# A change to a kernel

A Trainium2 kernel in Tile. Each change is traced through the code before it is run; then its result is given, and at the end why.

## The inputs

From the reference program:

~~~python
D_MODEL = 1024
BATCH = 1
SEQ = 512
DEPTH = 2
GRID_W = 64
CHUNK = 128
Q_BLOCK = 128
N_HEADS = 8
N_KV_HEADS = 2
HEAD_DIM = 64
GQA_GROUP = N_HEADS // N_KV_HEADS
ATTN_WIDTH = N_HEADS * HEAD_DIM
KV_WIDTH = N_KV_HEADS * HEAD_DIM
SG_HEADS = 8
SG_HEAD_DIM = 64
SG_WIDTH = SG_HEADS * SG_HEAD_DIM
MIX_WIDTH = ATTN_WIDTH + SG_WIDTH
IN_WIDTH = ATTN_WIDTH + 2 * KV_WIDTH + 2 * SG_WIDTH
D_FF = 2816
CONV_W = 3
ROPE_THETA = 10000.0
EPS = 1e-6
MIX_WIDTH_2 = D_MODEL
ATTN_HEAD_DIM = 64
ATTN_WIDTH_2 = MIX_WIDTH_2 // 4
ATTN_HEADS = ATTN_WIDTH_2 // ATTN_HEAD_DIM
DILATED_PATTERNS = ((128, 1), (512, 4), (2048, 16))
CONV_CH = MIX_WIDTH_2 // 4
CONV_WIDTH = 31
GDN_HEAD_DIM = 128
GDN_WIDTH = MIX_WIDTH_2 - ATTN_WIDTH_2 - CONV_CH
GDN_HEADS = GDN_WIDTH // GDN_HEAD_DIM
GDN_CONV_WIDTH = 4
GDN_CHUNK = 64
FFN_HIDDEN = ((8 * D_MODEL + 3 * 256 - 1) // (3 * 256)) * 256
IN_WIDTH_2 = sum(IN_SPLIT_SIZES)
RMS_EPS = 1e-6
LN_EPS = 1e-5
L2_EPS = 1e-6
def setup_inputs(seed=0):
    out = dict(first_inputs(seed))
    for name, value in second_inputs(seed + 1).items():
        if name != "x":
            out[name + "_2"] = value
    return out
def setup_inputs(seed=0):
    import zlib
    import numpy as np
    out = dict(_drawn_inputs(seed))
    spreads = {}
    factors = {}
    for name, (base, spread) in spreads.items():
        noise = np.random.default_rng([zlib.crc32(name.encode()), seed]).standard_normal(out[name].shape)
        drawn = base * np.exp(spread * noise) if base else spread * noise
        out[name] = jnp.asarray(drawn.astype(out[name].dtype))
    for name, factor in factors.items():
        out[name] = (out[name] * factor).astype(out[name].dtype)
    return out
~~~

## The kernel

This version passes the check below. Parts that the changes do not touch are left out, as marked.

~~~python
from contextlib import ExitStack
import numpy as np
import concourse.bass as bass
import concourse.tile as tile
from concourse import mybir
from concourse._compat import with_exitstack
F32 = mybir.dt.float32
F32R = mybir.dt.float32r
U8 = mybir.dt.uint8
AF = mybir.ActivationFunctionType
ALU = mybir.AluOpType
AX = mybir.AxisListType
# ... lines 13 to 18 left out
KF = 22
# ... lines 20 to 43 left out
class Driver:
# ... lines 45 to 53 left out
    def job(self, gen):
        self.jobs.append(gen)
    def _step_fg(self):
# ... lines 57 to 65 left out
        try:
            r = next(best[4])
        except StopIteration:
# ... lines 69 to 76 left out
    def _step_dense(self):
        n = 0
        while True:
# ... lines 80 to 88 left out
            try:
                r = next(j[1])
            except StopIteration:
# ... lines 92 to 110 left out
    K = Ctx()
    K.tc, K.nc, K.A, K.out = tc, tc.nc, A, out
    ep = lambda **kw: ctx.enter_context(tc.tile_pool(**kw))
    K.const = ep(name="const", bufs=1)
    K.xp = ep(name="xp", bufs=1)
    K.hp = ep(name="hp", bufs=16)
    K.wp = ep(name="wp", bufs=3)
    K.tp = ep(name="tp", bufs=2)
    K.np = ep(name="np", bufs=2)
    K.psd = ep(name="psd", bufs=3, space=PSUM)
    K.psm = ep(name="psm", bufs=5, space=PSUM)
    K.uid = 0
    K.drv = Driver()
    K.wlist, K.wraw, K.wsplit, K.wpos, K.wfree = [], [], [], 0, 0
    K.wkept, K.keep = set(), None
    K.pool = None
    return K
def tl(K, tag, bufs, dt=F32, n=512, pool=None):
    return (pool or K.pool).tile([128, n], dt, tag=tag, bufs=bufs, name=_nm(K, tag))
def x_slot(K, k, nm="x"):
    return K.xp.tile([128, 512], F32, tag=f"x{k}", name=_nm(K, nm))
def x_spill(K):
    for k in range(KD):
        K.nc.sync.dma_start(out=K.xd[k], in_=K.x[k])
def x_fill(K):
    K.x = [x_slot(K, k) for k in range(KD)]
    for k in range(KD):
        K.nc.sync.dma_start(out=K.x[k], in_=K.xd[k])
def h_tile(K, nm="h", dt=F32R):
    return K.hp.tile([128, 512], dt, tag="h", name=_nm(K, nm))
def tiny(K, n, tag="t", bufs=3):
    w = (n + 7) // 8 * 8
    return K.tp.tile([128, w], F32, tag=f"{tag}_{w}", bufs=bufs, name=_nm(K, tag))[:, :n]
# ... lines 144 to 146 left out
    return K.psd.tile([128, 512], F32, tag="d", name=_nm(K, "pd"))
def ps_m(K):
    return K.psm.tile([128, 512], F32, tag="m", name=_nm(K, "pm"))
# ... lines 150 to 162 left out
def plan_w(K, layers):
    A, W = K.A, K.wlist
    def add(src, n=1024):
# ... lines 166 to 168 left out
    for blk, i in layers:
        if blk == "1":
# ... lines 171 to 175 left out
            for t in range(KF):
                add(A["w_up"][i, t])
                add(A["w_up"][i, KF + t])
            for m in range(8):
                add(A["w_down"][i, m], KF * 128)
        else:
# ... lines 182 to 186 left out
            for t in range(KF):
                add(A["w_gate_2"][i, t])
                add(A["w_up_2"][i, t])
            for m in range(6):
                add(A["w_down_2"][i, m], KF * 128)
            for k0 in range(0, KF, 8):
                for m in (6, 7):
                    n = min(1024, KF * 128 - k0 * 128)
# ... lines 195 to 197 left out
def load_w(K):
    _, src, n = K.wlist[len(K.wraw)]
    raw = K.wp.tile([128, 1024], F32, tag="wr", bufs=2, name=_nm(K, "wr"))
    K.nc.sync.dma_start(out=raw[:, :n], in_=src)
    K.wraw.append(raw)
def w_ahead(K, upto, fine=False):
# ... lines 204 to 206 left out
    while len(K.wsplit) < min(upto, len(K.wlist)) and len(K.wsplit) < K.wfree + 3:
        j = len(K.wsplit)
        raw, n = K.wraw[j], K.wlist[j][2]
        if j in K.wkept:
            if K.keep is None:
                break
# ... lines 213 to 220 left out
            continue
        hi = K.wp.tile([128, 1024], F32R, tag="wh", name=_nm(K, "wh"))
        lo = K.wp.tile([128, 1024], F32R, tag="wl", name=_nm(K, "wl"))
        with K.tc.high_priority(offset=0 if fine else 300):
            if n == THIN:
                nc.gpsimd.memset(hi[:, 2 * n:2 * n + 64].bitcast(F32), 0.0)
                parts = hi[:, :2 * n].rearrange("p (k s m) -> p k s m", s=2, m=32)
                src = raw[:, :n].rearrange("p (k m) -> p k m", m=32)
                nc.scalar.copy(out=parts[:, :, 0, :], in_=src)
                nc.vector.tensor_tensor(parts[:, :, 1, :], src, parts[:, :, 0, :].bitcast(F32), ALU.subtract)
                lo = hi
            else:
                step = 512 if fine else n
                for c in range(0, n, step):
                    cs = slice(c, min(c + step, n))
                    nc.scalar.copy(out=hi[:, cs], in_=raw[:, cs])
                    nc.vector.tensor_tensor(lo[:, cs], raw[:, cs], hi[:, cs].bitcast(F32), ALU.subtract)
        K.wsplit.append((hi, lo))
def next_w(K, want):
    pos = K.wpos
    assert str(K.wlist[pos][0]) == str(want), (pos, K.wlist[pos][0], want)
    K.wpos += 1
    w_ahead(K, pos + 1)
    assert len(K.wsplit) > pos, "no room for weights"
    return K.wsplit[pos]
def done_w(K, n=1, fine=False):
    K.wfree += n
    w_ahead(K, K.wpos + n, fine)
def mm3(K, ps, hi, lo, k, xhi, xlo, start, stop):
    nc = K.nc
    if isinstance(hi, list):
        hi, lo, k = hi[k // 4], lo[k // 4], k % 4
    wh, wl = hi[:, k * 128:(k + 1) * 128], lo[:, k * 128:(k + 1) * 128]
    nc.tensor.matmul(ps, wh, xhi, start=start, stop=False)
    nc.tensor.matmul(ps, wh, xlo, start=False, stop=False)
    nc.tensor.matmul(ps, wl, xhi, start=False, stop=stop)
def job_parts(H):
    if not H.split_jobs:
        return [slice(0, 512)]
    H.split_jobs -= 1
    return HALF
def deliver(K, H, post, ps, opened):
    ok = lambda: H.rB is not None and (opened is None or opened())
    if ok():
        post(ps)
        return
    def g():
        yield ok
        post(ps)
        yield 0, 0
    K.drv.spawn(g(), -2)
def fed(H, p, k):
    return lambda: H.fed[p.stop > 256] > k
def thin_job(K, src, H, post, opened=None):
    def g():
        yield lambda: K.wpos - K.wfree <= 2
        ps = ps_d(K)
        w, _ = next_w(K, src)
        parts = job_parts(H)
        for p in parts:
            for k in range(KD):
                yield fed(H, p, k)
                wk = w[:, k * 64:k * 64 + 128]
                K.nc.tensor.matmul(ps[:, p], wk, H.hi[k][:, p], start=(k == 0), stop=False)
                K.nc.tensor.matmul(ps[:, p], wk, H.lo[k][:, p], start=False, stop=(k == KD - 1))
                if k == 1:
                    w_ahead(K, K.wpos + 1)
                yield 2 * MM / len(parts)
# ... lines 289 to 295 stand in the diff
        H.spare -= spare
        ps = ps_m(K) if spare else ps_d(K)
        hi, lo = next_w(K, src)
        parts = job_parts(H)
        for p in parts:
            for k in range(KD):
                yield fed(H, p, k)
                mm3(K, ps[:, p], hi, lo, k, H.hi[k][:, p], H.lo[k][:, p], k == 0, k == KD - 1)
                if k == 1:
                    w_ahead(K, K.wpos + 1)
                if k < KD - 1 or p is not parts[-1]:
                    yield 3 * MM / len(parts)
# ... lines 308 to 313 stand in the diff
        ps = ps_d(K)
        for k0 in range(0, KF, 8):
            hi, lo = next_w(K, src)
            for k in range(min(8, KF - k0)):
                mm3(K, ps, hi, lo, k, gh[k0 + k], gl[k0 + k], k0 + k == 0, k0 + k == KF - 1)
                if k == 1:
                    w_ahead(K, K.wpos + 1)
                yield 3 * MM
            done_w(K)
        post(ps)
    K.drv.job(g())
def last_pair(K, src, xh, xl, order, post, keep=None):
    n = len(order)
    def g():
        yield lambda: K.wpos - K.wfree <= 1
        ps = [[ps_m(K), ps_m(K)], [ps_d(K), ps_d(K)]]
        def mm(p, hv, j, w):
            hs, k = HALF[hv], order[p]
            mm3(K, ps[hv][j][:, :256], *w[j], p % 8 if n > 8 else k, xh[k][:, hs], xl[k][:, hs], p == 0, p == n - 1)
        ws = []
        if n > 8:
            w = [next_w(K, src(6)), next_w(K, src(7))]
            for p in range(8):
                for c in range(4):
                    mm(p, c // 2, c % 2, w)
                if p in (1, 3):
                    K.keep = keep
                    w_ahead(K, K.wpos + p // 2 + 1)
                    K.keep = None
                yield 6 * MM
            done_w(K, 2, True)
            ws.append([next_w(K, src(6)), next_w(K, src(7))])
        ws.append([next_w(K, src(6)), next_w(K, src(7))])
        p0 = 8 if n > 8 else 0
        for hv in range(2):
            for j in range(2):
                for p in range(p0, n):
                    yield lambda: xh[order[p]] is not None
                    mm(p, hv, j, ws[(p - p0) // 8])
                    yield 1.5 * MM
                yield lambda: post() is not None
                post().add_half(6 + j, ps[hv][j][:, :256], hv)
                if hv:
                    done_w(K, 1, True)
            post().stats(hv)
    K.drv.job(g())
def split_into(K, hi, lo, src, act=True):
    nc = K.nc
    if act:
        nc.scalar.copy(out=hi, in_=src)
    else:
        nc.gpsimd.tensor_scalar(hi, src, 1.0, 0.0, ALU.mult, ALU.add)
    nc.vector.tensor_tensor(lo, src, hi.bitcast(F32), ALU.subtract)
UP, DN = slice(0, 64), slice(64, 128)
def stack_q(K, sa, sb, src):
    nc = K.nc
    for s, own, other in ((sa, UP, DN), (sb, DN, UP)):
        nc.scalar.copy(out=s[own, :], in_=src[own, :])
        nc.vector.tensor_tensor(s[other, :], src[own, :], s[own, :].bitcast(F32), ALU.subtract)
def low_keys(K):
    lo = tl(K, "nsq", 2, F32R, pool=K.np), tl(K, "nsq", 2, F32R, pool=K.np)
    for t, other in zip(lo, (DN, UP)):
        K.nc.gpsimd.memset(t[other, :].bitcast(F32), 0.0)
    return lo
def stack_k(K, ka, kb, lo, src):
    nc = K.nc
    for s, l, own, other in ((ka, lo[0], UP, DN), (kb, lo[1], DN, UP)):
        nc.scalar.copy(out=s[own, :], in_=src[own, :])
        nc.scalar.copy(out=s[other, :], in_=src[own, :])
        nc.vector.tensor_tensor(l[own, :], src[own, :], s[own, :].bitcast(F32), ALU.subtract)
def tok_sums(K, acc, n=4, tag="ts"):
    v = tiny(K, n, tag)
    K.nc.vector.tensor_reduce(v, tok_transpose(K, acc).rearrange("p (a d) -> p a d", a=n), AX.X, ALU.add)
    return v
def rsqrt_of(K, src, n, scale, eps, tag):
    nc = K.nc
    v = tiny(K, n, tag + "v")
    nc.vector.tensor_scalar(v, src, scale, eps, ALU.mult, ALU.add)
    r = tiny(K, n, tag + "r")
    nc.gpsimd.tensor_tensor(r, v, K.mhalf.to_broadcast([128, n]), ALU.pow)
    return r
def bcast_cols(K, r, sb=None):
    nc = K.nc
    ps = ps_m(K)
    for b in range(NB):
        nc.tensor.transpose(ps[:, b * 128:(b + 1) * 128], r[:, b:b + 1].to_broadcast([128, 128]), K.ident)
    if sb is not None:
        nc.scalar.copy(out=sb, in_=ps)
        return sb
    return ps
class Norm:
    def __init__(self, K, gcol):
        self.K, self.gcol = K, gcol
        self.hi, self.lo = [None] * KD, [None] * KD
        self.acc = None
        self.split_jobs = self.spare = 0
        self.rB = None
        self.fed = [0, 0]
    def feed_half(self, k, x, hv):
        K, nc = self.K, self.K.nc
        g = self.gcol[:, k:k + 1]
        hs = HALF[hv]
        if hv == 0:
            self.hi[k], self.lo[k] = h_tile(K, "hh"), h_tile(K, "hl")
        hi, lo = self.hi[k][:, hs], self.lo[k][:, hs]
        nc.scalar.activation(out=hi, in_=x[:, hs], func=AF.Identity, scale=g)
        nc.vector.scalar_tensor_tensor(lo, x[:, hs], g, hi.bitcast(F32), ALU.mult, ALU.subtract)
        self.fed[hv] = k + 1
    def square(self, k, x, sq):
        K, nc = self.K, self.K.nc
        if k == 0:
            self.acc = tl(K, "nacc", 1, pool=K.np)
            nc.scalar.activation(out=self.acc, in_=x, func=AF.Square)
            return
        nc.scalar.activation(out=sq, in_=x, func=AF.Square)
        (nc.vector if k == KD - 1 else nc.gpsimd).tensor_tensor(self.acc, self.acc, sq, ALU.add)
    def feed(self, k, x, last, squares=True):
        K, nc = self.K, self.K.nc
        g = self.gcol[:, k:k + 1]
        hi, lo = h_tile(K, "hh"), h_tile(K, "hl")
        nc.scalar.activation(out=hi, in_=x, func=AF.Identity, scale=g)
        nc.vector.scalar_tensor_tensor(lo, x, g, hi.bitcast(F32), ALU.mult, ALU.subtract)
        self.hi[k], self.lo[k] = hi, lo
        self.fed = [k + 1, k + 1]
        if not squares:
            return
        if self.acc is None:
            self.acc = tl(K, "nacc", 1, pool=K.np)
            nc.scalar.activation(out=self.acc, in_=x, func=AF.Square)
        else:
            sq = tl(K, "nsq", 2, pool=K.np)
            nc.scalar.activation(out=sq, in_=x, func=AF.Square)
            (nc.vector if last else nc.gpsimd).tensor_tensor(self.acc, self.acc, sq, ALU.add)
    def finish(self, then=None):
        K = self.K
        def g():
# ... lines 450 to 456 stand in the diff
                    yield 0, 800
            yield 0, 1500
            ps = tok_sums(K, self.acc)
            self.r = rsqrt_of(K, ps, NB, 1.0 / 1024, EPS, "norm")
            if then is not None:
                then()
            yield 436, 2400
            self.rB = bcast_cols(K, self.r, tl(K, "nrB", 1, pool=K.np))
            yield 436, 0
        K.drv.spawn(g(), -1)
def tok_transpose(K, src):
    ps = ps_m(K)
    for b in range(NB):
        K.nc.tensor.transpose(ps[:, b * 128:(b + 1) * 128], src[:, b * 128:(b + 1) * 128], K.ident)
    return ps
def rope(K, q, cos, sin, sh, a):
    nc = K.nc
    nc.vector.stream_shuffle(sh, q, SWAP16)
    nc.gpsimd.tensor_tensor(a, q, cos, ALU.mult)
    nc.vector.tensor_tensor(sh, sh, sin, ALU.mult)
    nc.vector.tensor_tensor(a, a, sh, ALU.add)
def block1_mix(K, i, H, F):
    nc, A, drv = K.nc, K.A, K.drv
    cols = K.cols1[i]
    col = lambda name, j=0, n=1: cols[:, C1[name] + j:C1[name] + j + n]
    w_in = A["w_in"][i]
    sgT = [tl(K, "sgT", 2), tl(K, "sgT", 2)]
    for j in range(2):
        K.side.dma_start(out=sgT[j], in_=A["sg_w"][i][:, j * 512:(j + 1) * 512])
    sgb = tl(K, "sgb", 1)
    for h in range(8):
        K.side.dma_start(out=sgb[(h % 2) * 64:(h % 2) * 64 + 64, (h // 2) * 128:(h // 2) * 128 + 128],
                            in_=A["sg_b"][i, h:h + 1, :].to_broadcast([64, 128]))
    rr2 = tiny(K, NB, "r2")
    H.finish(lambda: nc.vector.tensor_tensor(rr2, H.r, H.r, ALU.mult))
    b2 = lambda t: t.rearrange("p (b o) -> p b o", o=1).to_broadcast([128, NB, 2])
    h2 = lambda t: t.rearrange("p (b h) -> p b h", h=2)
    mh, ml = [None] * 8, [None] * 8
    st = Ctx()
    st.k = st.v = None
    st.acc_a = st.acc_s = None
    st.attn_done = 0
    st.flight = 0
    klo = low_keys(K)
    def qk_post(gcol, extra, then):
        def post(ps):
            sq = tl(K, "tmp", 5)
            nc.scalar.activation(out=sq, in_=ps, func=AF.Square)
            qg = tl(K, "qg", 1)
            nc.scalar.activation(out=qg, in_=ps, func=AF.Identity, scale=gcol)
            sh, rot = tl(K, "tmp", 5), tl(K, "ra", 1)
            def g():
                yield 0, 780
                pc = tok_sums(K, sq, 8)
                v = tiny(K, 8, "qv")
                nc.vector.tensor_tensor(h2(v), h2(pc), b2(rr2), ALU.mult)
                s = rsqrt_of(K, v, 8, extra / 64, extra * EPS, "q")
                s2 = tiny(K, 8, "qs")
                nc.gpsimd.tensor_tensor(h2(s2), h2(s), b2(H.r), ALU.mult)
                sx = tl(K, "tmp", 5)
                nc.scalar.copy(out=sx.rearrange("p (a d) -> p a d", d=64),
                               in_=s2.rearrange("p (a o) -> p a o", o=1).to_broadcast([128, 8, 64]))
                rope(K, qg, K.cos, K.sin, sh, rot)
                yield 436, 5200
                psb = tok_transpose(K, sx)
                nc.vector.tensor_tensor(rot, rot, psb, ALU.mult)
                start = then(rot)
                yield 436, 2600
                start()
# ... lines 526 to 533 left out
    def v_post(ps):
        vf = tl(K, "tmp", 5)
        nc.vector.tensor_tensor(vf, ps, H.rB, ALU.mult)
        def g():
            yield 0, 900
            pv = tok_transpose(K, vf)
            vt = tl(K, "vt", 1)
            nc.scalar.copy(out=vt, in_=pv)
            st.v = vt
        drv.spawn(g(), 1)
    def attn_chunk(c):
        def then(rot):
# ... lines 546 to 591 left out
            def normalize():
                rl = tiny(K, 8, "rl")
                nc.vector.reciprocal(rl, stc.l)
                sx = tl(K, "tmp", 5)
# ... lines 596 to 609 left out
        return then
    st.rB = {}
    def stats(which):
        acc = st.acc_a if which == "a" else st.acc_s
        def g():
            yield 0, 6000
            pc = tok_sums(K, acc)
            r = rsqrt_of(K, pc, NB, 1.0 / 512, EPS, "st" + which)
            yield 436, 3120
            st.rB[which] = bcast_cols(K, r, tl(K, "rB" + which, 1))
            yield 436, 0
        drv.spawn(g(), 0)
    def merged_split(idx, src, gcol):
# ... lines 623 to 630 left out
        else:
            sq = tl(K, "tmp", 5)
            nc.scalar.activation(out=sq, in_=src, func=AF.Square)
            nc.gpsimd.tensor_tensor(getattr(st, name), getattr(st, name), sq, ALU.add)
    vvb = [None] * 4
    st.vv = [False] * 4
    def vv_post(c):
        def post(ps):
            vv = tl(K, "pT", 5)
            nc.vector.tensor_tensor(vv, ps, H.rB, ALU.mult)
            nc.scalar.activation(out=vv, in_=vv, func=AF.Gelu_apprx_tanh)
            def g():
                yield 0, 7699
                pt = tok_transpose(K, vv)
                sq = tl(K, "tmp", 5)
                nc.scalar.activation(out=sq, in_=pt, func=AF.Square)
                ss = tiny(K, 8, "vss")
                d64 = lambda t: t.rearrange("p (a d) -> p a d", d=64)
                nc.vector.tensor_reduce(ss, d64(sq), AX.X, ALU.add)
                r = rsqrt_of(K, ss, 8, 1.0 / 64, EPS, "vv")
                vvb[c] = tl(K, "p", 6)
                nc.vector.tensor_tensor(d64(vvb[c]), d64(pt),
                                        r.rearrange("p (a o) -> p a o", o=1).to_broadcast([128, 8, 64]), ALU.mult)
                st.vv[c] = True
                yield 436, 0
            drv.spawn(g(), 1)
        return post
    st.sg_done = 0
    def u_post(c):
        def post(ps):
            u = tl(K, "pT", 5)
            nc.vector.tensor_tensor(u, ps, H.rB, ALU.mult)
            nc.scalar.activation(out=u, in_=u, func=AF.Gelu_apprx_tanh)
            def g():
                yield lambda: st.vv[c]
                yield 0, 6000
                pm = ps_m(K)
                for b in range(NB):
                    for j in range(2):
                        h = 2 * c + j
                        nc.tensor.matmul(pm[64 * j:64 * j + 64, b * 128:(b + 1) * 128],
                                         vvb[c][:, b * 128 + j * 64:b * 128 + j * 64 + 64],
                                         sgT[h // 4][:, (h % 4) * 128:(h % 4) * 128 + 128],
                                         start=True, stop=True)
                t = tl(K, "tmp", 5)
                nc.vector.scalar_tensor_tensor(r4(t), r4(pm), col("sgg", c),
                                               sgb[:, c * 128:(c + 1) * 128].rearrange(
                                                   "p (o d) -> p o d", o=1).to_broadcast([128, NB, 128]),
                                               ALU.mult, ALU.add)
                nc.vector.tensor_tensor(t, t, u, ALU.mult)
                merged_split(4 + c, t, col("sog", c))
                st.sg_done += 1
                if st.sg_done == 4:
                    stats("s")
                yield 1070, 0
            drv.spawn(g(), 1)
        return post
    for c in range(4):
        dense_job(K, w_in[10 + c], H, vv_post(c))
        dense_job(K, w_in[6 + c], H, u_post(c))
    dense_job(K, w_in[4], H, qk_post(col("kg"), 1.0, k_then))
    dense_job(K, w_in[5], H, v_post)
    for c in range(4):
        dense_job(K, w_in[c], H, qk_post(col("qg"), 64.0, attn_chunk(c)))
    def o_job(m, part, which):
        def g():
            ps = ps_m(K) if which == "a" and m == 3 else ps_d(K)
            hi, lo = next_w(K, A["w_o"][i, m])
            for k in range(4):
                yield lambda: mh[part + k] is not None
                mm3(K, ps, hi, lo, k, mh[part + k], ml[part + k], k == 0, k == 3)
                if k == 1:
                    w_ahead(K, K.wpos + 1)
                yield 3 * MM
            done_w(K)
            yield lambda: which in st.rB
            t = tl(K, "tmp", 5)
# ... lines 708 to 714 stand in the diff
    for part, which in ((4, "s"), (0, "a")):
        for m in range(8):
            o_job(m, part, which)
    drv.run()
def block1_ffn(K, i, F, Hn, gp, tp):
    nc, A, drv = K.nc, K.A, K.drv
    cols = K.cols1[i]
    col = lambda name, j=0, n=1: cols[:, C1[name] + j:C1[name] + j + n]
    F.finish()
    gh, gl = [None] * KF, [None] * KF
    part = {}
    def up_post(t, half):
        def post(ps):
            tt = t + half * KF
            h = tl(K, "fh", 2, pool=tp)
            nc.vector.tensor_tensor(h, ps, F.rB, ALU.mult)
            y = tl(K, f"fy{half}", 2, pool=tp)
            nc.scalar.activation(out=y, in_=h, func=AF.Identity, scale=col("cw1", tt), bias=col("cb", tt))
            nc.vector.scalar_tensor_tensor(y[:, 1:], h[:, :S - 1], col("cw0", tt), y[:, 1:], ALU.mult, ALU.add)
            nc.vector.scalar_tensor_tensor(y[:, :S - 1], h[:, 1:], col("cw2", tt), y[:, :S - 1],
                                           ALU.mult, ALU.add)
            if half == 0:
                nc.scalar.activation(out=y, in_=y, func=AF.Silu)
                part[t] = y
                return
            nc.gpsimd.tensor_tensor(y, y, part.pop(t), ALU.mult)
            gh[t], gl[t] = tl(K, "gh", KF, F32R, pool=gp), tl(K, "gl", KF, F32R, pool=gp)
# ... lines 742 to 749 stand in the diff
            if Hn is not None:
                Hn.feed(m, K.x[m], m == 7)
        return post
    drv.run()
    for m in range(8):
        down_job(K, A["w_down"][i, m], gh, gl, down_post(m))
    drv.run()
def tanh_silu2(K, th, y):
    nc = K.nc
    nc.scalar.activation(out=th, in_=y, func=AF.Tanh, scale=0.5)
    nc.vector.scalar_tensor_tensor(th, th, 1.0, y, ALU.add, ALU.mult)
def block2_mix(K, i, H, pre):
    nc, A, drv = K.nc, K.A, K.drv
    cols = K.cols2[i]
    col = lambda name, j=0, n=1: cols[:, C2[name] + j:C2[name] + j + n]
    w_in = A["w_in_2"][i]
    if pre is None:
        H.spare = 1
    x_spill(K)
    if pre is None:
        H.finish()
    mh, ml = [None] * 8, [None] * 8
    st = Ctx()
    st.ab = False
    hcol = lambda t, h: t.rearrange("p (b h o) -> p b h o", h=4, o=1)[:, :, h, :]
    bb4 = lambda ap: ap.to_broadcast([128, NB, 128])
    bb2 = lambda ap: ap.to_broadcast([128, 2, 128])
    rep2 = lambda t: bb2(t.rearrange("p (o t) -> p o t", o=1))
    keep = lambda tag, n=16: K.tp.tile([128, n], F32, tag=tag, bufs=1, name=_nm(K, tag))
    dwh = K.tp.tile([128, 64], F32, tag="dwh", bufs=1, name=_nm(K, "dwh"))
    nc.vector.tensor_scalar(dwh[:, :62], col("dw", 0, 62), 0.5, None, ALU.mult)
    onh = keep("onh")[:, 0:1]
    nc.vector.tensor_scalar(onh, col("onorm"), 0.5, None, ALU.mult)
    nc.scalar.activation(out=K.ea[i], in_=K.adt[i][:, 0:4], func=AF.Exp)
    hq, tot, egl, kdf = keep("hq", 64), keep("tot", 48), keep("egl", 32), keep("kdf")
    gneg, G, beta, eG = (hq[:, 16 * j:16 * j + 16] for j in range(4))
    GL = tot[:, 0:16]
    sl = [keep("sl0", 32), keep("sl1", 32)]
    swap = lambda t, c: t.rearrange("p (b c j) -> p b c j", c=2, j=64)[:, :, c, :]
    def ab_post(ps):
        ab, sw = tl(K, "z", 3), tl(K, "z", 3)
        nc.vector.tensor_tensor(ab[:64, :], ps, H.rB[:64, :], ALU.mult)
        for c in range(2):
            nc.scalar.copy(out=swap(sw[:64, :], c), in_=swap(ab[:64, :], 1 - c))
        def g():
            yield 0, 1900
            sab = tiny(K, 32, "sab", 1)
            pt3 = sab.rearrange("p (b c) -> p b c", c=8)
            pt = ps_m(K)
            for n, src in enumerate((ab, sw)):
                for b in range(NB):
                    nc.tensor.transpose(pt[:, n * 256 + b * 64:n * 256 + (b + 1) * 64],
                                        src[:64, b * 128:(b + 1) * 128], K.ident[:64, :64])
            for n in range(2):
                for b in range(NB):
                    nc.vector.tensor_reduce(
                        sab[:, b * 8:b * 8 + 8].rearrange("p (c two) -> p c two", two=2)[:, :, n],
                        pt[:, n * 256 + b * 64:n * 256 + (b + 1) * 64].rearrange(
                            "p (j c two) -> p two c j", j=2, two=2)[:, n, :4, :], AX.X, ALU.add)
            v3 = lambda t: t.rearrange("p (b h) -> p b h", h=4)
            o4 = lambda t: t.rearrange("p (o h) -> p o h", o=1).to_broadcast([128, NB, 4])
            ad, na, e, d, z, z2, p, sp = (tiny(K, 16, "ab", 8) for _ in range(8))
            nc.vector.tensor_tensor(v3(ad), pt3[:, :, 0:4], o4(K.adt[i][:, 4:8]), ALU.add)
            nc.scalar.activation(out=v3(beta), in_=pt3[:, :, 4:8], func=AF.Tanh, scale=0.5)
            nc.vector.tensor_scalar(beta, beta, 0.5, 0.5, ALU.mult, ALU.add)
            nc.vector.tensor_scalar(na, ad, -1.0, None, ALU.mult)
            nc.vector.tensor_tensor(na, na, ad, ALU.min)
# ... lines 817 to 869 left out
    def l2cols(pt, dst):
        sq = tl(K, "sq", 1)
        nc.scalar.activation(out=sq, in_=pt, func=AF.Square)
        nc.vector.tensor_reduce(dst, r4(sq), AX.X, ALU.add)
    CONV_LAT = 9000
    class Half:
        def __init__(self, hp):
            self.hp = hp
            self.knT, self.kg, self.kd, self.v, self.q = ([None, None] for _ in range(5))
# ... lines 879 to 890 left out
                def g():
                    yield 0, CONV_LAT
                    pt = tok_transpose(K, s2)
                    ss = tiny(K, 4, "kss")
                    l2cols(pt, ss)
                    rk = rsqrt_of(K, ss, 4, 1.0, 4e-6, "k")
                    kn = tl(K, "kn", 1)
                    nc.vector.tensor_tensor(r4(kn), r4(pt), bb4(rk.rearrange("p (b o) -> p b o", o=1)), ALU.mult)
                    yield 436, 6500
                    yield lambda: st.ab
                    pt2 = tok_transpose(K, kn)
                    self.knT[hl] = tl(K, "knT", 2)
                    nc.scalar.copy(out=self.knT[hl], in_=pt2)
                    self.kg[hl], self.kd[hl] = tl(K, "kg", 2), tl(K, "kd", 2)
                    nc.gpsimd.tensor_tensor(r4(self.kg[hl]), r4(kn), bb4(hcol(eG, h)), ALU.mult)
                    nc.gpsimd.tensor_tensor(r4(self.kd[hl]), r4(kn), bb4(hcol(kdf, h)), ALU.mult)
                    self.nk += 1
                    yield 436, 0
# ... lines 909 to 914 left out
                def g():
                    yield 0, CONV_LAT
                    pt = tok_transpose(K, self.q[hl])
                    l2cols(pt, self.sqq[:, 0:8].rearrange("p (b h o) -> p b h o", h=2, o=1)[:, :, hl, :])
                    self.nq += 1
                    if self.nq == 2:
                        v = tiny(K, 8, "sqv")
                        rq = self.rq
                        src = self.sqq[:, 0:8].rearrange("p (n c) -> p n c", c=2)
                        dst = v.rearrange("p (n c) -> p n c", c=2)
                        nc.vector.tensor_scalar(dst[:64], src[:64], 4e-6, None, ALU.add)
                        for c in range(2):
                            nc.vector.tensor_scalar(dst[64:, :, c], src[64:, :, 1 - c], 4e-6, None, ALU.add)
                        nc.gpsimd.tensor_tensor(rq[:, 0:8], v, K.mhalf.to_broadcast([128, 8]), ALU.pow)
                        nc.vector.tensor_scalar(rq[:, 0:8], rq[:, 0:8], 128.0 ** -0.5, None, ALU.mult)
                        nc.vector.tensor_tensor(rq[:, 8:16], rq[:, 0:8], rq[:, 0:8], ALU.mult)
                    yield 436, 0
# ... lines 932 to 937 left out
                def g():
                    yield 0, CONV_LAT
                    pt = tok_transpose(K, s2)
                    self.v[hl] = tl(K, "v_tok", 2)
                    nc.scalar.activation(out=self.v[hl], in_=pt, func=AF.Copy, scale=0.5)
                    self.nv += 1
                    yield 436, 0
                drv.spawn(g(), 2)
            return post
        def decays(self):
# ... lines 948 to 951 left out
            steps = tl(K, "sq", 1)
# ... lines 953 to 1031 left out
        def rec(self):
# ... lines 1033 to 1036 left out
            for b in range(NB):
# ... lines 1038 to 1087 left out
                sq = bt("osq", 1)
                nc.scalar.activation(out=sq, in_=o, func=AF.Square)
                ss = tiny(K, 2, "oss")
                nc.vector.tensor_reduce(ss, r2(sq), AX.X, ALU.add)
# ... lines 1092 to 1127 left out
    class Attn:
# ... lines 1129 to 1133 left out
        def qk_post(self, which):
            def post(ps):
# ... lines 1136 to 1138 left out
                rope(K, z, K.cos, K.sin, tl(K, "sq", 1), a)
                two = tl(K, "a" + which + "a", 1, F32R), tl(K, "a" + which + "b", 1, F32R)
                if which == "q":
                    stack_q(K, *two, a)
                    self.q = two
                else:
                    stack_k(K, *two, klo, a)
                    self.k = two
# ... lines 1147 to 1152 left out
            def g():
                yield 0, 900
                pv = tok_transpose(K, z)
                self.v = tl(K, "avt", 1)
                nc.scalar.copy(out=self.v, in_=pv)
                yield 436, 1950
                for qb in range(NB):
                    drv.spawn(self.unit(qb), 3)
# ... lines 1161 to 1236 left out
            def g():
                nc.scalar.activation(out=zt, in_=y, func=AF.Identity, scale=w(30), bias=col("dwb", c))
                for s in range(1, 31):
                    nc.vector.scalar_tensor_tensor(zt[:, s:], y[:, :S - s], w(30 - s), zt[:, s:],
                                                   ALU.mult, ALU.add)
                    if s % 2 == 0:
                        yield 0, 5500
                st.nc += 1
                if st.nc == 2:
                    drv.spawn(ln(), 3)
            drv.spawn(g(), 4)
        return post
    def ln():
# ... lines 1250 to 1254 left out
        acc = tl(K, "sq", 1)
        for c in range(2):
            nc.vector.tensor_tensor(zs[c], zs[c], pmu, ALU.subtract)
        nc.scalar.activation(out=acc, in_=zs[0], func=AF.Square)
        sq = tl(K, "cgt", 1)
        nc.scalar.activation(out=sq, in_=zs[1], func=AF.Square)
        yield 1700, 3800
        nc.vector.tensor_tensor(acc, acc, sq, ALU.add)
        pc = tok_sums(K, acc)
# ... lines 1264 to 1288 left out
    for what in ORDER2:
# ... lines 1290 to 1295 left out
        for t, post in zip(tiles2(what), posts):
            if pre is not None and len(posts2) <= PRE2:
                posts2.append(post)
            else:
                dense_job(K, w_in[t], H, post)
# ... lines 1301 to 1306 left out
    drv.job(in_done())
# ... lines 1308 to 1318 left out
    def out_job(m):
        def g():
            yield lambda: st.in_done
            ps = ps_d(K)
            hi, lo = next_w(K, A["w_out_2"][i, m])
            for n, k in enumerate(KORDER2):
                yield lambda k=k: mh[k] is not None
                mm3(K, ps, hi, lo, k, mh[k], ml[k], n == 0, n == KD - 1)
                if n in (1, 7):
                    (w_ahead(K, K.wpos + 1) if n == 1 else done_w(K))
                yield 3 * MM
            yield lambda: K.post is not None
            K.post.add(m, ps)
        drv.job(g())
    K.post = None
# ... lines 1334 to 1336 left out
    drv.run(fg_only=True)
class Post:
    def __init__(self, K, gcol, Nx, last_out):
        self.K, self.gcol, self.Nx, self.last_out = K, gcol, Nx, last_out
        self.ys, self.done = [None] * 8, [False, False]
        self.acc = tl(K, "pacc", 1)
# ... lines 1343 to 1345 left out
    def add(self, m, ps):
        K, nc = self.K, self.K.nc
        y = self.ys[m] = tl(K, "py", 6)
        nc.scalar.activation(out=y, in_=ps, func=AF.Identity, scale=self.gcol[:, m:m + 1])
        if m == 0:
            nc.scalar.activation(out=self.acc, in_=ps, func=AF.Square)
        else:
            sq = tl(K, "nsq", 2, pool=K.np)
            nc.scalar.activation(out=sq, in_=ps, func=AF.Square)
            nc.gpsimd.tensor_tensor(self.acc, self.acc, sq, ALU.add)
    def add_half(self, m, ps, hv):
        K, nc = self.K, self.K.nc
        hs = HALF[hv]
        sq = tl(K, "nsq", 2, pool=K.np)[:, :256]
        nc.scalar.activation(out=sq, in_=ps, func=AF.Square)
        nc.vector.tensor_tensor(self.acc[:, hs], self.acc[:, hs], sq, ALU.add)
# ... lines 1362 to 1370 left out
    def chain(self, hv):
        K, nc, Nx = self.K, self.K.nc, self.Nx
# ... lines 1373 to 1375 left out
        for b in range(2):
            nc.tensor.transpose(pt[:, b * 128:(b + 1) * 128], self.acc[:, hs][:, b * 128:(b + 1) * 128], K.ident)
# ... lines 1378 to 1407 left out
        if hv and Nx is not None:
            Nx.finish()
        self.finished = bool(hv)
        yield 0, 0
def ffn_jobs(K, i, F):
    nc, A = K.nc, K.A
    st = Ctx()
    st.gp = st.tp = None
    st.gh, st.gl = [None] * KF, [None] * KF
    part = {}
    def gate_post(t):
        def post(ps):
            z = tl(K, "fz", 2, pool=st.tp)
            nc.vector.tensor_tensor(z, ps, F.rB, ALU.mult)
            nc.scalar.activation(out=z, in_=z, func=AF.Silu)
            nc.gpsimd.tensor_tensor(z, z, F.rB, ALU.mult)
            part[t] = z
        return post
    def up_post(t):
        def post(ps):
            z = part.pop(t)
            nc.vector.tensor_tensor(z, ps, z, ALU.mult)
            st.gh[t], st.gl[t] = tl(K, "gh", KF, F32R, pool=st.gp), tl(K, "gl", KF, F32R, pool=st.gp)
            split_into(K, st.gh[t], st.gl[t], z)
        return post
    opened = lambda: st.tp is not None
    for t in range(KF):
        dense_job(K, A["w_gate_2"][i, t], F, gate_post(t), opened)
        dense_job(K, A["w_up_2"][i, t], F, up_post(t), opened)
    return st
PRE2 = 4
def pre_jobs(K, i, H):
    st = Ctx()
    st.posts = []
    opened = lambda: len(st.posts) > PRE2
    thin_job(K, K.A["w_ab_2"][i], H, lambda ps: st.posts[0](ps), opened)
    for n in range(PRE2):
        dense_job(K, K.A["w_in_2"][i, IN2[n]], H, lambda ps, n=n: st.posts[1 + n](ps), opened)
    return st
@with_exitstack
def build(ctx, tc, A, out, n1=2, n2=2):
    K = _setup(ctx, tc, A, out)
    nc, drv = K.nc, K.drv
    K.x = [x_slot(K, k) for k in range(KD)]
    dp = ctx.enter_context(tc.tile_pool(name="xd", bufs=1, space=bass.MemoryType.DRAM))
    K.xd = [dp.tile([128, 512], F32, tag=f"xd{k}", name=f"xd{k}") for k in range(KD)]
# ... lines 1454 to 1459 left out
        K.cols1 = [t[:, i * w1:(i + 1) * w1] for i in range(2)]
# ... lines 1461 to 1463 left out
        K.cols2 = [t[:, i * w2:(i + 1) * w2] for i in range(2)]
    def consts2():
        msk = K.const.tile([128, 640], U8, tag="msk", name="msk")
        for j, n in ((0, 512), (512, 128)):
            mf = tl(K, "nsq", 2, pool=K.np)[:, :n]
            nc.sync.dma_start(out=mf, in_=A["msk"][:, j:j + n])
            nc.scalar.copy(out=msk[:, j:j + n], in_=mf)
        K.pairs = msk[:, 0:64].rearrange("p (o d) -> p o d", o=1).to_broadcast([128, 8, 64])
        K.lvl = lambda lv, t: msk[:, 64 + 128 * lv + 64 * t:128 + 128 * lv + 64 * t].rearrange(
            "p (o d) -> p o d", o=1).to_broadcast([128, 8, 64])
        K.adt, K.ea = [], []
# ... lines 1475 to 1480 left out
        K.lnc = K.const.tile([128, 512], F32, tag="lnc", name="lnc")
# ... lines 1482 to 1489 left out
    K.ident, K.tri, K.same = (cst[:, j * 128:(j + 1) * 128] for j in range(3))
    K.mk, K.nstrict, K.tri64, K.id64 = (cst[:, 384 + j * 64:448 + j * 64] for j in range(4))
    K.ind = cst[:, 640:642]
    K.mhalf = cst[:, 642:643]
    K.mean256 = cst[:, 643:644].to_broadcast([128, 128])
    def load_rope(j):
        K.cos = K.const.tile([128, 512], F32, tag="cos", name=f"cos{j}")
        K.sin = K.const.tile([128, 512], F32, tag="sin", name=f"sin{j}")
        K.side.dma_start(out=K.cos, in_=A["rope"][:, (2 * j) * 512:(2 * j + 1) * 512])
        K.side.dma_start(out=K.sin, in_=A["rope"][:, (2 * j + 1) * 512:(2 * j + 2) * 512])
# ... lines 1500 to 1504 left out
    H = norm_of(layers[0])
    for k in range(KD):
        H.feed(k, K.x[k], k == KD - 1, not n1)
# ... lines 1508 to 1512 left out
    for n, (blk, i) in enumerate(layers):
        K.side = nc.scalar if n else nc.sync
# ... lines 1515 to 1521 left out
        if blk == "1":
            F = Norm(K, K.cols1[i][:, C1["fng"]:C1["fng"] + 8])
            F.spare = 2
            with pool(_nm(K, "mix")) as K.pool:
                same_place(K, K.pool)
                block1_mix(K, i, H, F)
            if n == 0 and n2:
                consts2()
            with pool(_nm(K, "ffg")) as gp, pool(_nm(K, "fft")) as tp:
                same_place(K, gp)
                block1_ffn(K, i, F, Hn, gp, tp)
# ... lines 1533 to 1535 left out
        else:
            cols = K.cols2[i]
            c8 = lambda name: cols[:, C2[name]:C2[name] + 8]
            F = Norm(K, c8("fpre"))
            with pool(_nm(K, "mix")) as K.pool:
                block2_mix(K, i, H, pre)
            with pool(_nm(K, "post")) as K.pool:
                P = K.post = Post(K, c8("apost"), F, False)
                x_fill(K)
                ffn = ffn_jobs(K, i, F)
                drv.run(until=lambda: P.finished)
            with pool(_nm(K, "ffg")) as gp:
                same_place(K, gp)
                with pool(_nm(K, "fft")) as tp:
                    ffn.gp, ffn.tp = gp, tp
                    drv.run()
                with pool(_nm(K, "post")) as K.pool:
                    P = Post(K, c8("fpost"), Hn, final)
                    for m in range(6):
                        down_job(K, A["w_down_2"][i, m], ffn.gh, ffn.gl, lambda ps, m=m: P.add(m, ps))
                    last_pair(K, lambda m: A["w_down_2"][i, m], ffn.gh, ffn.gl, range(KF), lambda: P,
                              lambda: [[tl(K, t, KF, F32R, pool=gp) for c in range(2)] for t in ("gh", "gl")])
                    pre = None if final else pre_jobs(K, layers[n + 1][1], Hn)
                    drv.run(until=lambda: P.finished)
        H = Hn
# ... lines 1561 to 1564 left out
    same = (p[:, None] // 64) == (p[None, :] // 64)
# ... lines 1566 to 1609 left out
def prepare(I):
    A = _consts()
    I = {k: np.asarray(v) for k, v in I.items()}
# ... lines 1613 to 1617 left out
    A["w_up"] = _tiles(I["w_up"])
# ... lines 1619 to 1636 left out
        A[n] = _tiles(I[n])
# ... lines 1638 to 1651 left out
    A = {k[3:-5]: nc.dram_tensor(k, a.shape, mybir.dt.from_np(a.dtype), kind="ExternalInput").ap()
         for k, a in arrays.items()}
# ... lines 1654 to 1659 left out
~~~

## The check

Each version is built for the chip and then run in the instruction-level simulator with its race detector on. The run must end, and the outputs must be finite and agree with the reference within bounds. A version can fail by a data race, a semaphore race, a deadlock, NaN or inf, wrong values, a read of memory that it has not written, or a refusal by the build. The simulator fills memory that was never written with NaN and refuses most reads of bytes that still belong to an earlier tile. Tile gives a tile its slot at its first write; tiles of one tag take their slots in the order in which the code first writes them, while other ready work may be reordered; a deadlock over slots is found when the kernel is built.

## Change 1, to the kernel above

~~~diff
--- before.py
+++ after.py
@@ -289,7 +289,7 @@
         done_w(K)
         deliver(K, H, post, ps[:64, :], opened)
     K.drv.job(g())
-def dense_job(K, src, H, post, opened=None):
+def dense_gen(K, src, H, post, opened=None):
     def g():
         yield lambda: K.wpos - K.wfree <= 2
         spare = H.spare > 0 and H.split_jobs == 0
@@ -308,6 +308,19 @@
         done_w(K)
         K.drv.clock += 3 * MM / len(parts)
         deliver(K, H, post, ps, opened)
+    return g()
+def dense_job(K, src, H, post, opened=None):
+    K.drv.job(dense_gen(K, src, H, post, opened))
+def pair_job(K, gens):
+    def g():
+        for n in (6, 99):
+            for x in gens:
+                for _ in range(n):
+                    try:
+                        r = next(x)
+                    except StopIteration:
+                        break
+                    yield r
     K.drv.job(g())
 def down_job(K, src, gh, gl, post):
     def g():
@@ -450,7 +463,7 @@
             if self.acc is None:
                 self.acc = tl(K, "nacc", 1, pool=K.np)
                 for k in range(KD):
-                    sq = tl(K, "tmp", 5) if k else self.acc
+                    sq = tl(K, "nsq", 2, pool=K.np) if k else self.acc
                     K.nc.scalar.activation(out=sq, in_=K.x[k], func=AF.Square)
                     if k:
                         K.nc.vector.tensor_tensor(self.acc, self.acc, sq, ALU.add)
@@ -708,7 +721,7 @@
             nc.vector.tensor_tensor(t, ps, st.rB[which], ALU.mult)
             if which == "a":
                 nc.vector.tensor_tensor(K.x[m], K.x[m], t, ALU.add)
-                F.feed(m, K.x[m], m == 7)
+                F.feed(m, K.x[m], m == 7, False)
             else:
                 nc.gpsimd.tensor_tensor(K.x[m], K.x[m], t, ALU.add)
         drv.job(g())
@@ -742,8 +755,12 @@
             split_into(K, gh[t], gl[t], y, act=False)
         return post
     for t in range(KF):
-        dense_job(K, A["w_up"][i, t], F, up_post(t, 0))
-        dense_job(K, A["w_up"][i, KF + t], F, up_post(t, 1))
+        two = [dense_gen(K, A["w_up"][i, half * KF + t], F, up_post(t, half)) for half in range(2)]
+        if t == 0:
+            pair_job(K, two)
+        else:
+            for x in two:
+                drv.job(x)
     def down_post(m):
         def post(ps):
             nc.vector.tensor_tensor(K.x[m], ps, K.x[m], ALU.add)
~~~

### Trace

1. Hunks in order.
   - `dense_job` becomes `dense_gen` plus a wrapper.
   - New `pair_job` interleaves two such generators. It touches weight positions (tags `wr`, `wh`, `wl`) and one PSUM tile per generator (tag `m` or `d`).
   - `Norm.finish`: for k = 1..7 the square scratch moves from tag `tmp` (5 slots, `K.pool`) to tag `nsq` (2 slots, `K.np`), same shape [128, 512] F32.
   - `o_job`: `F.feed(m, K.x[m], m == 7, False)` no longer accumulates squares, so `F.acc` stays None.
   - `block1_ffn`: the t = 0 pair goes through `pair_job`; later t are plain `drv.job(x)`.

2. `dense_gen` returns `g()`, and `dense_job` passes it to `K.drv.job`, so other callers get the same generator. The `spare` and `job_parts` reads are inside `g`, so they still happen at first execution. No difference for those callers.

3. `pair_job`, first trips. F has `spare = 2` and `split_jobs = 0`, so `parts` is one slice.
   - Generator 0, six `next` calls: the weight lambda; PSUM and `next_w` then fed(0); matmuls k=0; fed(1); matmuls k=1 with `w_ahead`; fed(2).
   - Generator 1 does the same six, then generator 0 finishes, then generator 1.
   - Total yields per generator are 1 + 8 + 7 = 16, below 6 + 99. `StopIteration` breaks only the innermost loop. Both complete.

4. Do weight positions stay in order? Let p = `wpos` = `wfree` after the mix part's `drv.run()`. Generator 0 takes p (`w_up[i, 0]`) and generator 1 takes p+1 (`w_up[i, KF]`), matching `plan_w`, which adds t then KF + t. At generator 1's k = 1, `w_ahead(K, p + 3)` splits a third pair, since `len(K.wsplit)` = p+2 is below `wfree + 3` = p+3. Tags `wh` and `wl` have 3 slots and p, p+1, p+2 fill them exactly. `done_w` at generator 0's end raises `wfree` to p+1, after its last read of p has been written.

5. Could the next job start between the two generators and meet the `assert` on `src`? That needs the pair's job to block before generator 1 has called `next_w`. Its conditions are `wpos - wfree <= 2` (0, then 1 for generator 1) and `fed`, with `F.fed = [8, 8]` once all eight `o_job` feeds have run. All are true, so nothing blocks. The driver's choice rule is left out; no printed condition makes it switch.

6. PSUM in the pair: two `ps_m` tiles, since `spare` goes 2, 1, 0, as with two consecutive jobs. They are different tiles of tag `m` (5 slots), so the interleaved accumulation groups lie in different banks. The Trainium skill's PSUM page says a `first_mm` matmul clears bits only in its own bank and quadrants, so the second group's start leaves the first group's sum alone.

7. F's squares. With `squares=False`, `F.feed` returns before `self.acc`. `F.finish()` in `block1_ffn` meets `self.acc is None`, allocates `nacc`, squares `K.x[0]` into it, and for k = 1..7 squares `K.x[k]` into `nsq` and adds. `K.x` is final by then, and `down_post` changes `K.x` only after the `drv.run()` before `down_job`. `K.pool` there is the closed mix pool, while `K.np` is open, so the new scratch is legal in that place. Values are right: all eight squares are summed.

8. The same `finish` code also serves H. In `build`, the calls are `H.feed(k, K.x[k], k == KD - 1, not n1)` with `n1=2`, so `squares` is False and `H.acc` is None on entering the first `block1_mix`. There `H.finish(lambda: ...)` takes the edited branch. Is the 2-slot tag `nsq` free then?

9. Order of writing in `block1_mix`. `H.finish` only spawns `g()`. Even if `spawn` took one step, k = 0 uses `self.acc` as `sq` and then reaches `yield 0, 800`, so no `nsq` tile is written. Next, in straight-line code, comes `klo = low_keys(K)`, which is `tl(K, "nsq", 2, F32R, pool=K.np)` twice, each at once written by `K.nc.gpsimd.memset(t[other, :].bitcast(F32), 0.0)`. `drv.run()` comes only at the end of the function. Tag `nsq` at that moment:
   - slot 0: `klo[0]`
   - slot 1: `klo[1]`
   - first scratch of `finish`, k = 1: third tile of the tag, needs one of them released.

10. When is `klo` released? A tile's release depends on all its accessors. `klo` is the `lo` argument of `stack_k`, which does `nc.vector.tensor_tensor(l[own, :], src[own, :], s[own, :].bitcast(F32), ALU.subtract)`, followed by the score matmuls. The body of `k_then` and the attention inner lines are left out. The only purpose printed for `low_keys` is this low half of K; block 2 shows the call as `stack_k(K, *two, klo, a)`. In block 1 the source is `rot`, handed over by `start = then(rot)` in `qk_post`.

11. What does `rot` wait for? `rot` is multiplied by `psb`, the transpose of `sx`, which is copied from `s2`. `s2` is `s` times `b2(H.r)`, and `s` comes from `v`, which used `rr2` = `H.r * H.r`. `H.r` is `rsqrt_of(K, tok_sums(K, self.acc), ...)`, and `self.acc` is complete only after the adds of k = 1..7, each reading an `nsq` scratch.

12. The circle closes:
    - the k = 1 Square needs an `nsq` slot, so it waits for the release of `klo[0]` or `klo[1]`;
    - that release waits for `stack_k` and the attention reads;
    - those wait for `rot`, for `H.r`, for `self.acc`;
    - `self.acc` waits for the k = 1 Square.

    Can reordering avoid it? The slot goes to tiles of a tag in the order of first writes, and both memsets are written first. The edges on the other side are data dependencies. Before the change the scratch came from `tmp` with 5 slots in the mix pool, which `klo` does not occupy, so the circle did not exist.

13. Is there the same trouble for F? F's scratch is written after the mix part, whose attention has read `klo` for the last time, so slots free normally. `nacc` has 1 slot: F's tile waits for H's, whose last reader is the transpose in `tok_sums`. That closes.

14. Weighing. The pairing of generators, the weight order and F's late squares all hold. The fault is the scratch tag in `finish` met by H in the first layer: two live `klo` tiles fill both `nsq` slots, and the squares their own users depend on queue behind them. It is present on every schedule and should be found when the kernel is built, before any value is computed. The one unprinted link is `k_then` using `klo`. The forecast is a slot deadlock.

Verdict before the run: it deadlocks (chance of passing: 4 in 100).

### Result

The version deadlocked.

~~~text
DeadlockException: Deadlock detected!
Tile nsq43_198 (needed by I-199, InstActivation from kernel.py::467) is waiting for a slot of tag 'nsq' of pool 'np' (bufs=2); all of that tag's slots are held by nsq38_183, nsq39_184.
Tile cos1_9194 (needed by I-9196, InstDMACopy from kernel.py::1515) is waiting for a slot of tag 'cos' of pool 'const' (bufs=1); all of that tag's slots are held by cos0_159.
Tile sin1_9195 (needed by I-9197, InstDMACopy from kernel.py::1516) is waiting for a slot of tag 'sin' of pool 'const' (bufs=1); all of that tag's slots are held by sin0_160.
Tile dwh3003_15429 (needed by I-15430, InstTensorScalarPtr from kernel.py::797) is waiting for a slot of tag 'dwh' of pool 'tp' (bufs=1); all of that tag's slots are held by dwh1921_9209.
Tile onh3004_15431 (needed by I-15432, InstTensorScalarPtr from kernel.py::799) is waiting for a slot of tag 'onh' of pool 'tp' (bufs=1); all of that tag's slots are held by onh1922_9211.
Tile pd67_327 (needed by I-328, InstMatmult from kernel.py::254) is waiting for a slot of tag 'd' of pool 'psd' (bufs=3); all of that tag's slots are held by pd41_189, pd47_228, pd54_268.
Tile wh90_432 (needed by I-434, InstTensorCopy from kernel.py::236) is waiting for a slot of tag 'wh' of pool 'wp' (bufs=3); all of that tag's slots are held by wh55_275, wh68_334, wh73_368.
Tile wr102_491 (needed by I-492, InstDMACopy from kernel.py::201) is waiting for a slot of tag 'wr' of pool 'wp' (bufs=2); all of that tag's slots are held by wr70_356, wr87_420.
If the tiles on a line above must be live at the same time, raise bufs= for their tag or give some of them another tag.
  line 1672, in kernel: with tile.TileContext(nc) as tc:
~~~

## Trying a fix

Steps 9 to 12 found it: nsq43_198 at I-199 is the k = 1 square of H.finish, and the holders nsq38_183 and nsq39_184 are the two low_keys tiles. H needs tmp back. F cannot share it, its mix pool being closed, so the caller must choose.

~~~diff
--- before.py
+++ after.py
@@ -458,5 +458,5 @@
             nc.scalar.activation(out=sq, in_=x, func=AF.Square)
             (nc.vector if last else nc.gpsimd).tensor_tensor(self.acc, self.acc, sq, ALU.add)
-    def finish(self, then=None):
+    def finish(self, then=None, mix=False):
         K = self.K
         def g():
@@ -464,5 +464,8 @@
                 self.acc = tl(K, "nacc", 1, pool=K.np)
                 for k in range(KD):
-                    sq = tl(K, "nsq", 2, pool=K.np) if k else self.acc
+                    if k:
+                        sq = tl(K, "tmp", 5) if mix else tl(K, "nsq", 2, pool=K.np)
+                    else:
+                        sq = self.acc
                     K.nc.scalar.activation(out=sq, in_=K.x[k], func=AF.Square)
                     if k:
@@ -502,5 +505,5 @@
                             in_=A["sg_b"][i, h:h + 1, :].to_broadcast([64, 128]))
     rr2 = tiny(K, NB, "r2")
-    H.finish(lambda: nc.vector.tensor_tensor(rr2, H.r, H.r, ALU.mult))
+    H.finish(lambda: nc.vector.tensor_tensor(rr2, H.r, H.r, ALU.mult), mix=True)
     b2 = lambda t: t.rearrange("p (b o) -> p b o", o=1).to_broadcast([128, NB, 2])
     h2 = lambda t: t.rearrange("p (b h) -> p b h", h=2)
~~~

H's seven scratch tiles return to the 5 slots of tmp, so the squares no longer wait for klo. F keeps nsq after the attention has finished with it. No tag or slot is added, so the space total stays. The remaining risk is a second fault hidden so far in pair_job or in F's late squares, where the driver's left-out choice rule and the PSUM tiles held until rB matter. Steps 3 to 7 make that unlikely. Chance of passing: 88 in 100.

The patched version passed the check.

The pass confirms that the circle over `nsq` is gone; the patched version was not run on a chip. The patch cures the fault and adds no order beyond that of the kernel before the change. It gives up `nsq` for `H` in `block1_mix`. "so the caller must choose" is too strong: a separate scratch tag in `K.np` could serve both callers, if space allows, which the printed lines do not show.

## Why change 1 failed

Tiles of one tag take their slots in the order in which the code first writes them, and when all the slots are taken a later tile waits for the release of an earlier one, which depends on all its accessors. The order of the slots comes from the stated check. Before the change, `finish` drew its scratch from `tmp` in `K.pool`, a tag that `klo` does not occupy, so the squares never waited for tiles whose users needed those same squares.

On a chip. The build stops while the instructions are being ordered, so no program exists and nothing reaches a chip.

The trace in hindsight. The forecast was right, and steps 8 to 12 decided it. Step 3's count of 1 + 8 + 7 = 16 yields holds, because k = 7 of the only part does not reach the last `yield`. The use of `klo` in `k_then` rests on left-out lines; the message's two holders, together with the order of writing, support it. The driver's choice rule in step 5 is left out too. The patched version keeps `pair_job`, and its pass found no fault in that order in the simulator. The same pass supports step 13's reading of F.

To carry over. When a scratch tile in a shared helper is moved to another tag, check every caller of the helper for tiles of that tag that are written earlier, fill all its slots and stay live until the helper's own result exists.
